# A change to a kernel

A Trainium2 kernel in raw Bass. Each change is traced through the code before it is run; then its result is given, and at the end why.

## The inputs

From the reference program:

~~~python
D_MODEL = 1024
BATCH = 1
SEQ = 256
DEPTH = 2
MIX_WIDTH = D_MODEL
GDN_HEADS = 4
GDN_HEAD_DIM = 128
GDN_WIDTH = GDN_HEADS * GDN_HEAD_DIM
GDN_CONV = 4
GDN_CHUNK = 64
NSA_HEADS = 8
NSA_KV_HEADS = 2
NSA_HEAD_DIM = 64
NSA_WIDTH = NSA_HEADS * NSA_HEAD_DIM
NSA_KV_WIDTH = NSA_KV_HEADS * NSA_HEAD_DIM
CMP_LEN = 32
CMP_STRIDE = 16
CMP_HIDDEN = 2 * NSA_HEAD_DIM
SEL_BLOCK = 64
N_SELECT = 16
WINDOW = 512
Q_BLOCK = 128
ROPE_THETA = 500000.0
ROT_DIM = NSA_HEAD_DIM // 4
D_FF = 2816
N_ADA = 9
NORM_EPS = 1e-6
IN_SIZES = (3 * GDN_WIDTH, GDN_WIDTH, GDN_HEADS, GDN_HEADS,
            NSA_WIDTH, NSA_KV_WIDTH, NSA_KV_WIDTH, NSA_KV_WIDTH,
            NSA_KV_WIDTH, NSA_KV_WIDTH, NSA_KV_WIDTH, 3 * NSA_HEADS)
IN_WIDTH = sum(IN_SIZES)
DEPTH_2 = 1
MLA_HEADS = 8
QK_NOPE = 64
QK_ROPE = 32
V_DIM = 64
Q_LORA = 384
KV_LORA = 256
ROPE_BASE = 10000.0
MLA_OUT = MLA_HEADS * V_DIM
RWKV_HEADS = 8
RWKV_HEAD = 64
RWKV_DIM = RWKV_HEADS * RWKV_HEAD
DECAY_LORA = 64
N_DIR = 2
def setup_inputs(seed=0):
    out = dict(first_inputs(seed))
    for name, value in second_inputs(seed + 1).items():
        if name != "x":
            out[name + "_2"] = value
    return out
def setup_inputs(seed=0):
    import zlib
    import numpy as np
    out = dict(_drawn_inputs(seed))
    spreads = {}
    factors = {'gdn_norm_g': 4.202,
     'cmp_pe_k': 4.237,
     'nsa_norm_g': 3.153,
     'norm_mix_g_2': 3.089,
     'q_norm_g_2': 8.0,
     'kv_norm_g_2': 4.82,
     'k_k_2': 25.93,
     'k_a_2': 2.877,
     'lnx_g_2': 43.56,
     'lnx_b_2': 58.6,
     'gate_b_2': 24.249,
     'router_expert_b_2': 51.6,
     'norm_final_g_2': 7.913,
     'norm_ffn_g_2': 8.0,
     'router_group_b_2': 8.0}
    for name, (base, spread) in spreads.items():
        noise = np.random.default_rng([zlib.crc32(name.encode()), seed]).standard_normal(out[name].shape)
        drawn = base * np.exp(spread * noise) if base else spread * noise
        out[name] = __import__('jax').numpy.asarray(drawn.astype(out[name].dtype))
    for name, factor in factors.items():
        out[name] = (out[name] * factor).astype(out[name].dtype)
    return out
~~~

## The kernel

This version passes the check below. Parts that the changes do not touch are left out, as marked.

~~~python
from contextlib import ExitStack
import numpy as np
import concourse.bass as bass
from concourse import mybir
F32 = mybir.dt.float32
I32 = mybir.dt.int32
ALU = mybir.AluOpType
ACT = mybir.ActivationFunctionType
AX_X = mybir.AxisListType.X
P = 128
D = 1024
KT = D // P
T = 256
TT = T // P
DEPTH = 2
D_FF = 2816
FT = D_FF // P
GDN_H = 4
NSA_R = 4
# ... lines 20 to 26 stand in the diff
BIG = 1e30
RING = 12
CHUNK = 1024
ADA = 72
ADA_FRONT = 2 * KT
FFN = 3 * FT
MIX = 27
INV_LEVELS = 7
GATES_EARLY = 7
STREAM = {}
_at = 0
STREAM["ada"] = _at
_at += ADA_FRONT
for _l in range(DEPTH):
    for _name, _n in (("ffn0", FFN), ("mix", MIX), ("cmp", 8), ("mixout", 8), ("ffn1", FFN)):
# ... lines 42 to 51 stand in the diff
def pairs_before(call):
    return sum(n for _, _, n in ADA_CALLS[1:call]) // 2
def pairs_in_slot(call, s):
    return sum(len(range(s, n // 2, ADA_SLOTS)) for _, _, n in ADA_CALLS[1:call])
BY_DVE = (0, 4)
NORMS_SHIFTED = (0, 1, 2, 3, 4, 5)
NORMS_TO_H = (0, 1, 2, 3, 4, 5, 7, 8)
def h_tile_of(n, k):
    by_act = [t for t in range(KT) if t not in BY_DVE]
    earlier = [m for m in NORMS_TO_H if m < n]
    if n in NORMS_SHIFTED and k in by_act:
        return "h_tile_act", len(by_act) * len(earlier) + by_act.index(k) + 1
    before = sum(len(BY_DVE) if m in NORMS_SHIFTED else KT for m in earlier)
    return "h_tile_dve", before + (BY_DVE.index(k) if n in NORMS_SHIFTED else k) + 1
PARAMS = {}
# ... lines 67 to 77 left out
N_PARAMS = _at
CONSTS = {}
_at = 0
# ... lines 81 to 94 stand in the diff
    t = {}
    t["ident"] = (i == j)
    t["ones"] = np.ones((P, P))
# ... lines 98 to 106 left out
    for name, block in (("perm_nsa", 64), ("perm_mla", 32)):
        half = 8 if block == 64 else 16
# ... lines 109 to 119 left out
    t["half_pi"] = np.full((P, 1), np.pi / 2)
    t["one"] = np.ones((P, 1))
    q = np.arange(T).reshape(TT, P).T[:, :, None]
# ... lines 123 to 129 stand in the diff
            b = 1 << level
            m = (i // (2 * b) == j // (2 * b)) & (i // b % 2 == 0) & (j // b % 2 == 1)
            masks.append(m if direction == 0 else m.T)
# ... lines 133 to 138 left out
def pack(x):
    f = np.float32
    def col_tiles(w):
        k, n = w.shape
        return w.reshape(k // P, P, n // P, P).transpose(2, 1, 0, 3).reshape(n // P, P, k)
    stream = np.zeros((N_CHUNKS + DEPTH * ADA - ADA_FRONT, P, CHUNK), f)
    def put(at, chunks):
        stream[at:at + len(chunks)] = chunks
    def swiglu(at, gate, up, down):
        n = len(gate)
        g = np.array([0] + [2 + 3 * i for i in range(n - 1)])
        o = np.array([4 + 3 * i for i in range(n - 1)] + [3 * n - 1])
        stream[at + g], stream[at + g + 1], stream[at + o] = gate, up, down
# ... lines 152 to 155 left out
    for l in range(DEPTH):
# ... lines 157 to 162 left out
        cols = [w[:, 0:2048], w[:, 2056:2568][:, nsa_q]]
# ... lines 164 to 182 left out
    wa = np.concatenate([x["w_up_2"][0].reshape(P, 512), x["a_up_2"][0].reshape(P, 512)], 1)
    gu = np.concatenate([x["g_up_2"][0], np.zeros((P, 512), f)], 1)
    put(STREAM["up"], np.stack([wa, gu]))
# ... lines 186 to 193 stand in the diff
        return np.broadcast_to(np.ascontiguousarray(v).reshape(1, -1), (P, v.size))
    two = lambda v: np.concatenate([v, v], -1)
# ... lines 196 to 212 left out
    }
    params = np.concatenate([np.asarray(p[n], f).reshape(P, -1) for n in PARAMS], 1)
# ... lines 215 to 223 stand in the diff
        if name not in sems:
            sems[name] = ctx.enter_context(nc.semaphore(name))
        return sems[name]
    def sb(name, shape, dt=F32):
        return ctx.enter_context(nc.sbuf_tensor(name, shape, dt))
    ring = sb("ring", [P, RING, 8, P])
    par = sb("par", [P, N_PARAMS])
    cst = sb("cst", [P, N_CONSTS])
    xt = sb("xt", [P, KT, T])
    h = sb("h", [P, KT, T])
    sq = sb("sq", [P, KT, T])
# ... lines 235 to 239 left out
    cond = sb("cond", [P, KT])
    cos_t = sb("cos_t", [P, T])
    sin_t = sb("sin_t", [P, T])
# ... lines 243 to 249 stand in the diff
    mod_rows = arena[:, 20000:20512]
    cond_chunk = cond[:, :].unsqueeze(1).unsqueeze(3).broadcast_to((P, 2, KT, P))
    ps = ctx.enter_context(nc.psum_tensor("ps", [P, 8, 512], F32))
    def bank(b, *dims):
        v = ps[:, b, :]
        if len(dims) == 2:
            return v[:, 0:dims[0] * dims[1]].rearrange("p (a b) -> p a b", b=dims[1])
        if len(dims) == 3:
            return v[:, 0:dims[0] * dims[1] * dims[2]].rearrange("p (a b c) -> p a b c", b=dims[1], c=dims[2])
        return v[:, 0:dims[0]] if dims else v
    def const(name, *dims):
        at, n = CONSTS[name]
        v = cst[:, at:at + n]
        if len(dims) == 2:
            return v.rearrange("p (a b) -> p a b", b=dims[1])
        return v
    def param(name, at=0, n=None):
        first, width = PARAMS[name]
        return par[:, first + at:first + at + (width if n is None else n)]
    ident, ones, block_ones = const("ident"), const("ones"), const("block_ones")
    eps_c = const("eps")
# ... lines 271 to 276 stand in the diff
        def __init__(self, eng, name):
            self.eng, self.sem, self.n = eng, S(name), 0
        def __call__(self, ins):
            self.n += 1
            ins.then_inc(self.sem, 1)
            self.eng.wait_ge(self.sem, self.n)
    steps = {}
    def own(eng, name):
        if name not in steps:
            steps[name] = Steps(eng, name)
        return steps[name]
    def bc(v, n, axis=1):
        shape = list(v.shape)
        shape.insert(axis, n)
        return v.unsqueeze(axis).broadcast_to(tuple(shape))
    def setup_act(act):
        act.dma_start(par[:, :], params).then_inc(S("tables_loaded"), 16)
        act.dma_start(cst[:, 0:N_EARLY], consts[:, 0:N_EARLY]).then_inc(S("tables_loaded"), 16)
        act.dma_start(xt[:, :, :], x_t).then_inc(S("x_loaded"), 16)
# ... lines 296 to 305 left out
        own_dve = own(dve, "dve_step")
# ... lines 307 to 332 left out
    def stream_sp(sp):
        for s in range(RING):
            sp.dma_start(ring[:, s], weights[s].rearrange("p (k n) -> p k n", n=P)).then_inc(landed[s], 16)
        turns = N_CHUNKS // RING
        with sp.Fori(1, turns) as turn:
            for s in range(RING):
                sp.wait_ge(S("chunk_used"), RING * turn + (s + 1 - RING))
                sp.dma_start(ring[:, s], weights[bass.ds(RING * turn + s, 1)].rearrange("a p (k n) -> p (a k) n", n=P))\
                  .then_inc(landed[s], 16)
# ... lines 342 to 347 stand in the diff
            for g in range(4):
                i = STREAM["ada"] + 2 * k + g // 2
                if g % 2 == 0:
                    wait_chunk(pe, i)
                cols = chunk(i).rearrange("p a n -> p (a n)")[:, (g % 2) * 512:(g % 2 + 1) * 512]
                mm = pe.matmul(ps[32 * g:32 * g + 32, 7, :], cond[:, k:k + 1].broadcast_to((P, 32)), cols,
                               start=(k == 0), stop=(k == KT - 1))
                if g % 2 == 1:
                    mm.then_inc(S("chunk_used"), 1)
# ... lines 357 to 368 left out
        first = N_CHUNKS + 2 * pairs_before(call)
# ... lines 370 to 391 left out
    def ada_pair_dve(dve, call, q, turn=None):
        before = pairs_before(call)
        at = 0 if turn is None else turn
# ... lines 395 to 400 left out
        into = ada_acc[:, 2 * q:2 * q + 2] if turn is None else ada_acc[:, bass.ds(turn * (2 * ADA_SLOTS) + 2 * q, 2)]
        dve.tensor_reduce(into, ada_scaled.rearrange("p a k n -> p a n k"), AX_X, ALU.add).then_inc(S("ada_reduced"), 1)
    def mod_dve(dve, call):
        own_dve = own(dve, "dve_step")
        l, at, width = ADA_CALLS[call]
# ... lines 406 to 452 left out
        own_dve = own(dve, "dve_step")
# ... lines 454 to 469 left out
    def wait_h(eng, n, k=None):
# ... lines 471 to 476 left out
    def ffn_pe(pe, n, first, base, norm, ada_call=None):
        per = RING // 3
        def up(f, turn=0):
            gate, value, _ = ffN_CHUNKS(first, f, n)
            for half, i in enumerate((gate, value)):
                wait_chunk(pe, i, turn)
                for k in range(KT):
                    if f == 0 and half == 0:
                        wait_h(pe, norm, k)
                    mm = pe.matmul(bank(4 + f % 2, 2, T)[:, half], chunk(i)[:, k], h[:, k],
                                   start=(k == 0), stop=(k == KT - 1))
                mm.then_inc(S("chunk_used"), 1)
        def down(f, turn=0):
            i = ffN_CHUNKS(first, f, n)[2]
            wait_chunk(pe, i, turn)
            for k in range(KT):
                mm = pe.matmul(bank(k // 2, 2, T)[:, k % 2], chunk(i)[:, k], hidden[:, f % 2],
                               start=(f == 0 and k % 2 == 0), stop=(f == n - 1), skip_group_check=True)
                if f == n - 1 and k in (1, 3, 5):
                    mm.then_inc(S("down_bank"), 1)
            mm.then_inc(S("chunk_used"), 1)
        up(0)
        up(1)
        pe.wait_ge(S("hidden_ready"), base + 1)
        down(0)
        turns = (n - 2) // per
        with pe.Fori(0, turns) as turn:
            for s in range(1, per + 1):
                up(s + 1, turn)
                pe.wait_ge(S("hidden_ready"), turn * per + (base + s + 1))
                down(s, turn)
        for s in range(turns * per + 1, n - 1):
            up(s + 1)
            pe.wait_ge(S("hidden_ready"), base + s + 1)
            down(s)
        if ada_call is not None:
            ada_sums_pe(pe, ada_call)
        pe.wait_ge(S("hidden_ready"), base + n)
        down(n - 1)
    def ffn_act(act, n, first, base):
        def gate(f, turn=None):
            at = 0 if turn is None else turn
            act.wait_ge(S("chunk_used"), 6 * at + ffN_CHUNKS(first, f, n)[1] + 1)
            if f >= 2:
                act.wait_ge(S("hidden_ready"), 2 * at + (base + f - 1))
            act.activation(silu_gate[:, f % 2], bank(4 + f % 2, 2, T)[:, 0], ACT.Silu).then_inc(S("silu_ready"), 1)
        gate(0)
        gate(1)
# ... lines 525 to 546 stand in the diff
            product(f)
            for _ in range(front[f]):
                ada_pair_dve(dve, ada_call, q)
# ... lines 550 to 562 left out
        for b in range(4):
            if b < 3:
                dve.wait_ge(S("down_bank"), 3 * ffn_call + b + 1)
            else:
# ... lines 567 to 576 stand in the diff
        v = arena[:, at:at + n]
        names = "abcd"[:len(dims)]
        if len(dims) == 1:
            return v
        return v.rearrange(f"p ({' '.join(names)}) -> p {' '.join(names)}", **dict(zip(names[1:], dims[1:])))
# ... lines 582 to 584 left out
    def inv_pool(pool, call, direction, lt_ready):
        base = 2 * INV_LEVELS * call
        pool.wait_ge(S("consts_loaded"), 16)
        for level in range(INV_LEVELS):
            for b in range(2):
                if level == 0:
                    pool.wait_ge(S("lt_ready"), lt_ready - 1 + b)
                elif level == 1:
                    pool.wait_ge(S("x_updated"), base + b + 1)
# ... lines 594 to 597 left out
    def inv_pe(pe, call):
        base = 2 * INV_LEVELS * call
# ... lines 600 to 620 left out
    def inv_act(act, call):
        base = 2 * INV_LEVELS * call
# ... lines 623 to 627 left out
    def inv_dve(dve, call):
        base = 2 * INV_LEVELS * call
# ... lines 630 to 665 left out
        first = STREAM["mix", l]
# ... lines 667 to 694 left out
    def compress_pe(pe, l):
        first = STREAM["cmp", l]
        for n, win in enumerate((win_v, win_k)):
            pe.wait_ge(S("windows_ready"), 2 * l + n + 1)
            for c in range(4):
                wait_chunk(pe, first + 4 * n + c)
                for g in range(2):
                    half = slice(64 * g, 64 * g + 64)
# ... lines 703 to 716 left out
    def mix_act(act, l):
        first = STREAM["mix", l]
# ... lines 719 to 755 left out
        for g in range(2):
            half = slice(64 * g, 64 * g + 64)
# ... lines 758 to 760 left out
        own_dve = own(dve, "dve_step")
# ... lines 762 to 885 left out
        own_dve = own(dve, "dve_step")
# ... lines 887 to 898 left out
            own_dve(dve.tensor_tensor(beta_mask[:, c], bank(beta_b, 4, P), bc(const("strict"), 4), ALU.mult))
# ... lines 900 to 928 left out
        base = 16 * l
# ... lines 930 to 978 left out
        base = 16 * l
# ... lines 980 to 1013 left out
        own_dve = own(dve, "dve_step")
        base = 16 * l
# ... lines 1016 to 1033 left out
        causal = const("causal", TT, T)
# ... lines 1035 to 1069 left out
    def back_dve(dve, first, call, gate_col=None):
# ... lines 1071 to 1086 left out
        first = STREAM["mla"]
# ... lines 1088 to 1096 left out
        for n, (mean, tiles) in enumerate((("mean_q", range(0, 3)), ("mean_kv", range(3, 5)))):
            for k in tiles:
                mm = pe.matmul(bank(n, T), const(mean), sq[:, k], start=(k == tiles[0]), stop=(k == tiles[-1]))
        mm = pe.matmul(bank(3, T), const("perm_mla"), lat[:, 5], start=True, stop=True)
# ... lines 1101 to 1103 left out
        for name, at, parts, evac in (("uq", 0, 3, 6), ("ukv", 3, 2, 14)):
# ... lines 1105 to 1167 left out
        first = STREAM["mla"]
# ... lines 1169 to 1205 left out
        own_dve = own(dve, "dve_step")
# ... lines 1207 to 1270 left out
    def rwkv_pe(pe):
        first = STREAM["rwkv"]
# ... lines 1273 to 1291 left out
        up = STREAM["up"]
        wait_chunk(pe, up)
        for d in range(2):
# ... lines 1295 to 1315 left out
            for s in range(2):
# ... lines 1317 to 1349 left out
                for hd in range(8):
                    ct = hd // 2
                    cols = slice(ct * P, (ct + 1) * P)
# ... lines 1353 to 1374 left out
        first = STREAM["rwkv"]
# ... lines 1376 to 1427 left out
    def rwkv_dve(dve):
        own_dve = own(dve, "dve_step")
# ... lines 1430 to 1458 left out
        for d in range(2):
# ... lines 1460 to 1474 left out
            into = bonus if d == 0 else b_hat
# ... lines 1476 to 1530 left out
    def merge_pe(pe):
        first = STREAM["gate_late"]
        pe.wait_ge(S("head_std"), 3 * DEPTH + 3)
        for j in range(16 - GATES_EARLY):
# ... lines 1535 to 1538 left out
            mm.then_inc(S("chunk_used"), 1)
        pe.wait_ge(S("rwkv_out"), 1)
        for n, (name, src) in enumerate((("br_mla", o_mla), ("br_rwkv", yw))):
            for j in range(KT):
                i = STREAM[name] + j // 2
                pe.wait_ge(S("branch_evac"), max(KT * n + j - 3, 0))
# ... lines 1545 to 1548 left out
                mm.then_inc(S("branch_tile" if j % 2 == 0 else "chunk_used"), 1)
        pe.wait_ge(S("branch_evac"), 2 * KT)
        back_pe(pe, STREAM["out"], DEPTH, sq)
    def merge_act(act):
        for j in range(16 - GATES_EARLY):
# ... lines 1554 to 1559 stand in the diff
        for n, name in enumerate(("br_mla", "br_rwkv")):
            for j in range(KT):
                if j % 2 == 0:
                    dve.wait_ge(S("branch_tile"), 4 * n + j // 2 + 1)
                else:
                    dve.wait_ge(S("chunk_used"), STREAM[name] + j // 2 + 1)
                if n == 0:
                    dve.tensor_tensor(sq[:, j], bank(4 + j % 4, T), gate_tile(j), ALU.mult).then_inc(S("branch_evac"), 1)
                else:
# ... lines 1569 to 1615 stand in the diff
        def first_largest(values, n, top, eq, at, idx, hot):
            own_dve(dve.tensor_reduce(top, values, AX_X, ALU.max))
            own_dve(dve.tensor_tensor(eq, values, bc(top, n, axis=2), ALU.is_equal))
# ... lines 1619 to 1649 stand in the diff
            stream_sp(sp)
            for b in range(4):
                sp.wait_ge(S("x_ready"), 4 * (3 * DEPTH + 3) + b + 1)
                sp.dma_start(out[:, 2 * b:2 * b + 2], xt[:, 2 * b:2 * b + 2, :]).then_inc(S("out_stored"), 16)
            sp.wait_ge(S("out_stored"), 64)
        @block.tensor
        def _(pe):
# ... lines 1657 to 1673 left out
            mla_pe(pe)
            rwkv_pe(pe)
# ... lines 1676 to 1682 stand in the diff
            setup_act(act)
            for l in range(DEPTH):
# ... lines 1685 to 1696 left out
            mla_act(act)
            rwkv_act(act)
# ... lines 1699 to 1705 stand in the diff
            for l in range(DEPTH):
                ada_pool(pool, 2 * l + 1)
                inv_pool(pool, l, 0, gdn_lt(l) + 2)
                if l + 1 < DEPTH:
                    ada_pool(pool, 2 * l + 2)
# ... lines 1711 to 1716 stand in the diff
            for l in range(DEPTH):
                norm_dve(dve, 3 * l, mod_a[:, 0], mod[:, 0:KT], ada_call=0 if l == 0 else None)
                ffn_dve(dve, FT, STREAM["ffn0", l], 2 * l * FT, mod_g[:, 0], 2 * l, ada_call=2 * l + 1)
# ... lines 1720 to 1728 left out
            mla_dve(dve)
            rwkv_dve(dve)
# ... lines 1731 to 1744 stand in the diff
    build(nc, *args)
    r = run_bass_kernel_spmd(nc, [{f"in_{n}": packed[n] for n in names}], core_ids=[0])
    return np.ascontiguousarray(r.results[0]["out_t"].transpose(2, 1, 0)).reshape(1, T, D)
~~~

## The check

Each version is built for the chip and then run in the instruction-level simulator with its race detector on. The run must end, and the outputs must be finite and agree with the reference within bounds. A version can fail by a data race, a semaphore race, a deadlock, NaN or inf, wrong values, a read of memory that it has not written, or a refusal by the build. The simulator fills memory that was never written with NaN and refuses most reads of bytes that still belong to an earlier tile.

## Change 1, to the kernel above

~~~diff
--- before.py
+++ after.py
@@ -20,7 +20,9 @@
 CMP_LEN, CMP_STRIDE = 32, 16
 N_CMP = (T - CMP_LEN) // CMP_STRIDE + 1
 N_EXP, N_GRP, D_EXP = 32, 4, 256
-ET = N_EXP * D_EXP // P
+QUAD, SLOTS = 4, 32
+QUADS, OVER = N_EXP // QUAD, 4
+PIECES = 6
 EPS = 1e-6
 LNX_EPS = 64e-5
 KAPPA = float(np.exp(np.float32(-0.5)))
@@ -42,10 +44,13 @@
         STREAM[_name, _l] = _at
         _at += _n
 for _name, _n in (("mla", 6), ("uq", 3), ("ukv", 3), ("rwkv", 15), ("gate", GATES_EARLY), ("up", 2), ("gate_late", 16 - GATES_EARLY),
-                  ("br_mla", 4), ("br_rwkv", 4), ("out", 8), ("moe", 3 * ET)):
+                  ("br_mla", 4), ("br_rwkv", 4), ("out", 8)):
     STREAM[_name] = _at
     _at += _n
 N_CHUNKS = _at
+N_MOE = (QUADS - 1) * QUAD * PIECES
+MOE_ORDER = (("expert", 0), ("expert", 1), ("expert", 2), ("over", 0), ("expert", 3), ("expert", 4), ("over", 1),
+             ("expert", 5), ("over", 2), ("expert", 6), ("over", 3), ("expert", 7))
 ADA_CALLS = ((0, 0, ADA_FRONT), (0, ADA_FRONT, ADA - ADA_FRONT), (1, 0, ADA // 3), (1, ADA // 3, ADA - ADA // 3))
 ADA_PLANS = {1: ((2, 2), 8), 2: ((2, 1), 3), 3: ((2, 1), 7)}
 ADA_SLOTS = 3
@@ -81,14 +86,16 @@
 for _name, _n in (
     ("ident", P), ("ones", P), ("mean_d", P), ("inv_freq", 1), ("eps", 1), ("lnx_eps", 1), ("half_pi", 1), ("one", 1),
     ("mean_gdn", P), ("block_ones", P), ("block_mean", P),
-    ("mean_q", P), ("mean_kv", P), ("triu", P), ("cum_mask", P), ("strict", P), ("perm_nsa", P), ("perm_mla", P),
-    ("causal", TT * T), ("cmp_mask", TT * 16), ("iota", 36),
+    ("mean_q", P), ("mean_kv", P), ("triu", P), ("cum_mask", P), ("perm_nsa", P), ("perm_mla", P),
+    ("causal", TT * T), ("cmp_mask", TT * 16),
     ("inv_masks", 2 * INV_LEVELS * P), ("cos_mla", T), ("sin_mla", T), ("wkv_masks", 2 * 3 * P),
+    ("strict", P), ("iota", P), ("iota_p", 1), ("thresholds", T // SLOTS - 1),
 ):
     CONSTS[_name] = (_at, _n)
     _at += _n
 N_CONSTS = _at
 N_EARLY = CONSTS["mean_gdn"][0]
+N_TEMPS = CONSTS["strict"][0] - N_EARLY
 def constants():
     f = np.float32
     i, j = np.arange(P)[:, None], np.arange(P)[None, :]
@@ -123,7 +130,9 @@
     t["causal"] = np.where(np.arange(T)[None, None, :] <= q, 0.0, -BIG)
     end = np.arange(16) * CMP_STRIDE + CMP_LEN - 1
     t["cmp_mask"] = np.where((end <= q) & (np.arange(16) < N_CMP), 0.0, -BIG)
-    t["iota"] = np.broadcast_to(np.arange(36), (P, 36))
+    t["iota"] = np.broadcast_to(np.arange(P), (P, P))
+    t["iota_p"] = np.arange(P)[:, None]
+    t["thresholds"] = np.broadcast_to(SLOTS * np.arange(1, T // SLOTS), (P, T // SLOTS - 1))
     masks = []
     for direction in range(2):
         for level in range(INV_LEVELS):
@@ -186,8 +195,9 @@
     for name, w in (("br_mla", x["w_br_mla_2"][0]), ("br_rwkv", x["w_br_rwkv_2"][0])):
         put(STREAM[name], w.reshape(4, P, 4, 2, P).transpose(2, 1, 3, 0, 4).reshape(4, P, CHUNK))
     put(STREAM["out"], col_tiles(x["w_out_2"][0]))
-    experts = [np.concatenate([col_tiles(x[n][0, e]) for e in range(N_EXP)]) for n in ("w1_2", "w3_2")]
-    swiglu(STREAM["moe"], experts[0], experts[1], x["w2_2"][0].reshape(ET, P, D))
+    up = np.concatenate([x["w1_2"][0], x["w3_2"][0]], 2).reshape(N_EXP, KT, P, 2 * D_EXP).transpose(0, 2, 1, 3)
+    down = x["w2_2"][0].reshape(N_EXP, D_EXP // P, P, D).transpose(0, 2, 1, 3)
+    experts = np.concatenate([up.reshape(N_EXP * P, KT * 2 * D_EXP), down.reshape(N_EXP * P, -1)], 1).astype(f)
     def feat(v):
         return np.ascontiguousarray(v).reshape(-1, P).T
     def rows(v):
@@ -215,9 +225,9 @@
     assert params.shape == (P, N_PARAMS)
     x_t = x["x"].reshape(T, KT, P).transpose(2, 1, 0)
     pos = np.broadcast_to(x["positions"].reshape(1, T).astype(np.int32), (P, T))
-    return {"weights": stream, "params": params, "consts": constants(),
+    return {"weights": stream, "experts": np.ascontiguousarray(experts), "params": params, "consts": constants(),
             "x_t": np.ascontiguousarray(x_t), "pos": np.ascontiguousarray(pos)}
-def build(nc, weights, params, consts, x_t, pos, out):
+def build(nc, weights, experts, params, consts, x_t, pos, out):
     ctx = ExitStack()
     sems = {}
     def S(name):
@@ -243,7 +253,7 @@
     silu_gate = sb("silu_gate", [P, 2, T])
     hidden = sb("hidden", [P, 2, T])
     hid_raw = sb("hid_raw", [P, 2, T])
-    arena = sb("arena", [P, 23700])
+    arena = sb("arena", [P, QUAD * PIECES * CHUNK])
     ada_pair = arena[:, 0:6 * CHUNK].rearrange("p (s a k n) -> p s a k n", s=ADA_SLOTS, a=2, n=P)
     ada_scaled = arena[:, 6 * CHUNK:8 * CHUNK].rearrange("p (a k n) -> p a k n", a=2, n=P)
     ada_acc = arena[:, 8 * CHUNK:8 * CHUNK + (ADA - ADA_FRONT) * P].rearrange("p (j n) -> p j n", n=P)
@@ -271,6 +281,8 @@
     landed = [S(f"chunk_landed{i}") for i in range(RING)]
     def chunk(i):
         return ring[:, i % RING]
+    def flat_chunk(i):
+        return chunk(i).rearrange("p a n -> p (a n)")
     def wait_chunk(eng, i, turn=0):
         eng.wait_ge(landed[i % RING], 16 * (i // RING + 1) + 16 * turn)
     class Steps:
@@ -342,6 +354,13 @@
         for i in range(turns * RING, N_CHUNKS):
             sp.wait_ge(S("chunk_used"), i + 1 - RING)
             sp.dma_start(chunk(i), weights[i].rearrange("p (k n) -> p k n", n=P)).then_inc(landed[i % RING], 16)
+        with sp.Fori(0, QUADS - 1) as quad:
+            for i in range(QUAD * PIECES):
+                piece, e = i // QUAD, i % QUAD
+                sp.wait_ge(S("chunk_used"), quad * (QUAD * PIECES) + (N_CHUNKS + i + 1 - RING))
+                sp.dma_start(flat_chunk(N_CHUNKS + i),
+                             experts[bass.ds(quad * (QUAD * P) + (QUAD + e) * P, P), piece * CHUNK:(piece + 1) * CHUNK])\
+                  .then_inc(landed[(N_CHUNKS + i) % RING], 16)
     def ada_front_pe(pe):
         pe.wait_ge(S("cond_ready"), 1)
         for k in range(KT):
@@ -525,22 +544,14 @@
         with act.Fori(0, (n - 2) // 2) as turn:
             gate(2, turn)
             gate(3, turn)
-    def ffn_dve(dve, n, first, base, gate_col, ffn_call, weight=None, ada_call=None):
+    def ffn_dve(dve, n, first, base, gate_col, ffn_call, ada_call=None):
         def product(f, turn=None):
             at = 0 if turn is None else turn
             dve.wait_ge(S("silu_ready"), 2 * at + (base + f + 1))
             if f >= 2:
                 dve.wait_ge(S("chunk_used"), 6 * at + ffN_CHUNKS(first, f - 2, n)[2] + 1)
             up = bank(4 + f % 2, 2, T)[:, 1]
-            if weight is None:
-                dve.tensor_tensor(hidden[:, f % 2], silu_gate[:, f % 2], up, ALU.mult).then_inc(S("hidden_ready"), 1)
-                return
-            dve.tensor_tensor(hid_raw[:, f % 2], silu_gate[:, f % 2], up, ALU.mult).then_inc(S("hid_raw"), 1)
-            dve.wait_ge(S("hid_raw"), 2 * at + (f + 1))
-            w = weight[:, f // 2, :] if turn is None else weight[:, bass.ds(turn + f // 2, 1), :].rearrange("p a t -> p (a t)")
-            dve.tensor_tensor(hidden[:, f % 2], hid_raw[:, f % 2], w, ALU.mult).then_inc(S("hidden_ready"), 1)
-        if weight is not None:
-            dve.wait_ge(S("weight_rows"), N_EXP // 2)
+            dve.tensor_tensor(hidden[:, f % 2], silu_gate[:, f % 2], up, ALU.mult).then_inc(S("hidden_ready"), 1)
         front, turns = ((0, 0), 0) if ada_call is None else ADA_PLANS[ada_call]
         q = 0
         for f in range(2):
@@ -567,10 +578,7 @@
                 dve.wait_ge(S("chunk_used"), first + 3 * n)
             for k in (2 * b, 2 * b + 1):
                 into = bank(b, 2, T)[:, k % 2]
-                if gate_col is None:
-                    last = dve.tensor_tensor(xt[:, k], into, xt[:, k], ALU.add)
-                else:
-                    last = dve.scalar_tensor_tensor(xt[:, k], into, gate_col[:, k:k + 1], xt[:, k], ALU.mult, ALU.add)
+                last = dve.scalar_tensor_tensor(xt[:, k], into, gate_col[:, k:k + 1], xt[:, k], ALU.mult, ALU.add)
             last.then_inc(S("x_ready"), 1)
     def place(at, *dims):
         n = int(np.prod(dims))
@@ -1554,6 +1562,11 @@
             act.wait_ge(S("chunk_used"), STREAM["gate_late"] + j + 1)
             act.activation(gate_tile(GATES_EARLY + j), bank(j % 4, T), ACT.Sigmoid, bias=param("gate_b", GATES_EARLY + j, 1))\
                .then_inc(S("gate_evac"), 1)
+        act.wait_ge(S("branch_evac"), 2 * KT)
+        for piece in range(PIECES):
+            act.dma_start(region[:, :, piece * CHUNK:(piece + 1) * CHUNK],
+                          experts[0:QUAD * P, piece * CHUNK:(piece + 1) * CHUNK].rearrange("(e p) n -> p e n", p=P))\
+               .then_inc(S(f"region_landed{region_sem(piece)}"), 16)
     def merge_dve(dve):
         own_dve = own(dve, "dve_step")
         dve.wait_ge(S("gate_evac"), 16 - GATES_EARLY)
@@ -1569,47 +1582,64 @@
                     own_dve(dve.tensor_tensor(mixed_part[:, j % 2], bank(4 + j % 4, T), gate_tile(KT + j), ALU.mult))
                     dve.tensor_tensor(sq[:, j], sq[:, j], mixed_part[:, j % 2], ALU.add).then_inc(S("branch_evac"), 1)
         back_dve(dve, STREAM["out"], DEPTH)
-    weight_rows = place(0, N_EXP, T)
-    logit_t = place(8192, T)
-    logits, shown = place(8448, TT, 36), place(8520, TT, 4)
-    g_eq, g_at, g_hot, g_pen = (place(8528 + 8 * n, TT, 4) for n in range(4))
-    e_masked, e_eq, e_at, e_hot1, e_hot2, e_weight = (place(8560 + 64 * n, TT, 32) for n in range(6))
-    g_max, g_idx, g_sum, m1, m2, e_idx, e_gap, e_exp, e_w1, e_w2 = (place(8944 + 2 * n, TT) for n in range(10))
-    weight_t = place(9000, T)
+    region = arena[:, :].rearrange("p (e n) -> p e n", e=QUAD)
+    REGION_FIRST = (16, 16, 32, 32)
+    def region_sem(piece):
+        return piece if piece < 2 else piece // 2 + 1
+    def late(at, *dims):
+        n = int(np.prod(dims))
+        assert at + n <= N_TEMPS
+        v = cst[:, N_EARLY + at:N_EARLY + at + n]
+        names = "abcd"[:len(dims)]
+        if len(dims) == 1:
+            return v
+        return v.rearrange(f"p ({' '.join(names)}) -> p {' '.join(names)}", **dict(zip(names[1:], dims[1:])))
+    logits, shown = late(0, TT, 36), late(72, TT, 4)
+    g_eq, g_at, g_hot, g_pen = (late(80 + 8 * n, TT, 4) for n in range(4))
+    e_masked, e_eq, e_at, hot, e_pos, e_pos_v, e_weight = (late(112 + 64 * n, TT, 32) for n in range(7))
+    e_hot, e_part = late(560, 2, TT, 32), late(688, 2, TT, 32)
+    g_max, g_idx, g_sum, m1, m2, e_idx, e_gap, e_exp, e_w1 = (late(816 + 2 * n, TT) for n in range(9))
+    e_w = late(836, 2, TT)
+    spare, spare_sum, spare_end = late(840, N_EXP, T // SLOTS - 1), late(1064, N_EXP), late(1096, N_EXP)
+    before, after = late(1128, QUAD * OVER, N_EXP), late(1640, QUAD * OVER)
+    row_f, row = late(1656, QUAD * OVER), late(1672, QUAD * OVER).bitcast(I32)
+    over_at, over_at_quad = late(1688, 2, TT), late(1692, OVER, 2, TT)
+    slot_hot, slot_w = late(1708, 2, TT, P), late(2220, 2, TT, P)
+    slot_part = late(2732, TT, P)
+    to_tok = late(2988, 2, T)
+    h_tok = sq[:, :, :].rearrange("p a t -> p (a t)").rearrange("p (t d) -> p t d", t=TT)
+    x_slot = h[:, 0:4, :].rearrange("p a (b s) -> p (a b) s", s=P)
+    y_slot = h[:, 4:8, :].rearrange("p a t -> p (a t)")
+    hid_slot, hid_feat = hidden[:, 0], hid_raw[:, 0].rearrange("p (a s) -> p a s", s=P)
+    LOGITS_DONE, H_TURNED, POS_DONE = 1, 1, 6
+    GROUP_ARG, HOT_READY, GAP_READY, ROWS_READY = 1, 2, 3, 4
+    H_TOK, GROUP_EXP, GAP_EXP = 4, 5, 6
     def route_pe(pe):
         for k in range(KT):
             wait_h(pe, 8, k)
-            mm = pe.matmul(ps[0:36, 0, 0:T], param("router_w", 36 * k, 36), h[:, k], start=(k == 0), stop=(k == KT - 1))
-        mm.then_inc(S("logits_done"), 1)
-        pe.wait_ge(S("logits_t"), 1)
+            for t in range(TT):
+                mm = pe.matmul(ps[:, t, 0:36], h[:, k, t * P:(t + 1) * P], param("router_w", 36 * k, 36), start=(k == 0), stop=(k == KT - 1))
+        mm.then_inc(S("route_by_pe"), 1)
         for t in range(TT):
-            mm = pe.transpose(bank(1, TT, 36)[:, t], logit_t[0:36, t * P:(t + 1) * P], ident[0:36, 0:36])
-        mm.then_inc(S("logits_turned"), 1)
-        pe.wait_ge(S("weights_ready"), 1)
+            for b in range(2):
+                for k in range(4):
+                    mm = pe.transpose(bank(4 + 2 * t + b, 4, P)[:, k], h[:, 4 * b + k, t * P:(t + 1) * P], ident)
+                mm.then_inc(S("route_by_pe"), 1)
+        pe.wait_ge(S("route_by_dve"), HOT_READY)
+        pe.matmul(ps[:, 2, 0:32], const("strict"), hot[:, 0], start=True, stop=True)
+        pe.matmul(ps[:, 2, 32:64], const("strict"), hot[:, 1], start=True, stop=False)
+        pe.matmul(ps[:, 2, 32:64], ones, hot[:, 0], start=False, stop=True)
         for t in range(TT):
-            mm = pe.transpose(ps[0:N_EXP, 2, t * P:(t + 1) * P], e_weight[:, t, :], ident)
-        mm.then_inc(S("weights_turned"), 1)
-        pe.wait_ge(S("weights_t"), 1)
-        for n in range(N_EXP // 2):
-            if n >= 4:
-                pe.wait_ge(S("weight_rows"), n - 3)
-            for e in range(2):
-                one_hot = ident[0:N_EXP, 2 * n + e:2 * n + e + 1].broadcast_to((N_EXP, P))
-                mm = pe.matmul(bank(4 + n % 4, 2, T)[:, e], one_hot, weight_t[0:N_EXP, :], start=True, stop=True)
-            mm.then_inc(S("weight_rows_done"), 1)
-        pe.wait_ge(S("weight_rows"), N_EXP // 2)
+            mm = pe.matmul(ps[:, 3, 0:32], ones, hot[:, t], start=(t == 0), stop=(t == TT - 1))
+        mm.then_inc(S("route_by_pe"), 1)
     def route_act(act):
-        act.wait_ge(S("logits_done"), 1)
-        act.activation(logit_t[0:36, :], ps[0:36, 0, 0:T], ACT.Copy).then_inc(S("logits_t"), 1)
-        act.wait_ge(S("group_arg"), 1)
-        act.activation(shown[:, :, :], shown[:, :, :], ACT.Exp).then_inc(S("group_exp"), 1)
-        act.wait_ge(S("gap_ready"), 1)
-        act.activation(e_exp, e_gap, ACT.Exp).then_inc(S("gap_exp"), 1)
-        act.wait_ge(S("weights_turned"), 1)
-        act.activation(weight_t[0:N_EXP, :], ps[0:N_EXP, 2, 0:T], ACT.Copy).then_inc(S("weights_t"), 1)
-        for n in range(N_EXP // 2):
-            act.wait_ge(S("weight_rows_done"), n + 1)
-            act.activation(weight_rows[:, 2 * n:2 * n + 2, :], bank(4 + n % 4, 2, T), ACT.Copy).then_inc(S("weight_rows"), 1)
+        for b in range(4):
+            act.wait_ge(S("route_by_pe"), H_TURNED + b + 1)
+            act.activation(h_tok[:, b // 2, (b % 2) * 512:(b % 2 + 1) * 512], bank(4 + b), ACT.Copy).then_inc(S("route_by_act"), 1)
+        act.wait_ge(S("route_by_dve"), GROUP_ARG)
+        act.activation(shown[:, :, :], shown[:, :, :], ACT.Exp).then_inc(S("route_by_act"), 1)
+        act.wait_ge(S("route_by_dve"), GAP_READY)
+        act.activation(e_exp, e_gap, ACT.Exp).then_inc(S("route_by_act"), 1)
     def route_dve(dve):
         own_dve = own(dve, "dve_step")
         iota = const("iota")
@@ -1619,31 +1649,224 @@
             own_dve(dve.scalar_tensor_tensor(at, eq, -1000.0, bc(iota[:, 0:n], TT), ALU.mult, ALU.add))
             own_dve(dve.tensor_reduce(idx, at, AX_X, ALU.min))
             own_dve(dve.tensor_tensor(hot, at, bc(idx, n, axis=2), ALU.is_equal))
-        dve.wait_ge(S("logits_turned"), 1)
-        own_dve(dve.tensor_tensor(logits[:, :, :], bank(1, TT, 36), bc(param("router_b"), TT), ALU.add))
-        groups, experts = logits[:, :, 0:N_GRP], logits[:, :, N_GRP:36]
+        dve.wait_ge(S("route_by_pe"), LOGITS_DONE)
+        own_dve(dve.tensor_tensor(logits[:, :, :], ps[:, 0:2, 0:36], bc(param("router_b"), TT), ALU.add))
+        groups, by_expert = logits[:, :, 0:N_GRP], logits[:, :, N_GRP:36]
         first_largest(groups, N_GRP, g_max, g_eq[:, :, :], g_at[:, :, :], g_idx, g_hot[:, :, :])
-        dve.tensor_tensor(shown[:, :, :], groups, bc(g_max, N_GRP, axis=2), ALU.subtract).then_inc(S("group_arg"), 1)
+        dve.tensor_tensor(shown[:, :, :], groups, bc(g_max, N_GRP, axis=2), ALU.subtract).then_inc(S("route_by_dve"), 1)
         own_dve(dve.tensor_scalar(g_pen[:, :, :], g_hot[:, :, :], 1.0, BIG, ALU.subtract, ALU.mult))
         per = N_EXP // N_GRP
         for t in range(TT):
-            last = dve.tensor_tensor(e_masked[:, t].rearrange("p (g e) -> p g e", e=per), experts[:, t].rearrange("p (g e) -> p g e", e=per),
+            last = dve.tensor_tensor(e_masked[:, t].rearrange("p (g e) -> p g e", e=per), by_expert[:, t].rearrange("p (g e) -> p g e", e=per),
                                      bc(g_pen[:, t], per, axis=2), ALU.add)
         own_dve(last)
-        first_largest(e_masked[:, :, :], N_EXP, m1, e_eq[:, :, :], e_at[:, :, :], e_idx, e_hot1[:, :, :])
-        own_dve(dve.scalar_tensor_tensor(e_masked[:, :, :], e_hot1[:, :, :], -BIG, e_masked[:, :, :], ALU.mult, ALU.add))
-        first_largest(e_masked[:, :, :], N_EXP, m2, e_eq[:, :, :], e_at[:, :, :], e_idx, e_hot2[:, :, :])
-        dve.tensor_tensor(e_gap, m2, m1, ALU.subtract).then_inc(S("gap_ready"), 1)
-        dve.wait_ge(S("group_exp"), 1)
+        first_largest(e_masked[:, :, :], N_EXP, m1, e_eq[:, :, :], e_at[:, :, :], e_idx, e_hot[:, 0])
+        own_dve(dve.scalar_tensor_tensor(e_masked[:, :, :], e_hot[:, 0], -BIG, e_masked[:, :, :], ALU.mult, ALU.add))
+        first_largest(e_masked[:, :, :], N_EXP, m2, e_eq[:, :, :], e_at[:, :, :], e_idx, e_hot[:, 1])
+        dve.tensor_tensor(hot[:, :, :], e_hot[:, 0], e_hot[:, 1], ALU.add).then_inc(S("route_by_dve"), 1)
+        dve.tensor_tensor(e_gap, m2, m1, ALU.subtract).then_inc(S("route_by_dve"), 1)
+        dve.wait_ge(S("route_by_dve"), HOT_READY)
+        dve.wait_ge(S("route_by_act"), GROUP_EXP)
         own_dve(dve.tensor_reduce(g_sum, shown[:, :, :], AX_X, ALU.add))
-        dve.wait_ge(S("gap_exp"), 1)
+        dve.wait_ge(S("route_by_act"), GAP_EXP)
         own_dve(dve.tensor_scalar(e_w1, e_exp, 1.0, None, ALU.add))
         own_dve(dve.tensor_tensor(e_w1, e_w1, g_sum, ALU.mult))
-        own_dve(dve.reciprocal(e_w1, e_w1))
-        own_dve(dve.tensor_tensor(e_w2, e_w1, e_exp, ALU.mult))
-        dve.tensor_tensor(e_hot1[:, :, :], e_hot1[:, :, :], bc(e_w1, N_EXP, axis=2), ALU.mult)
-        own_dve(dve.tensor_tensor(e_hot2[:, :, :], e_hot2[:, :, :], bc(e_w2, N_EXP, axis=2), ALU.mult))
-        dve.tensor_tensor(e_weight[:, :, :], e_hot1[:, :, :], e_hot2[:, :, :], ALU.add).then_inc(S("weights_ready"), 1)
+        own_dve(dve.reciprocal(e_w[:, 0], e_w1))
+        own_dve(dve.tensor_tensor(e_w[:, 1], e_w[:, 0], e_exp, ALU.mult))
+        own_dve(dve.tensor_tensor(e_part[:, :, :, :], e_hot[:, :, :, :], bc(e_w[:, :, :], N_EXP, axis=3), ALU.mult))
+        dve.tensor_tensor(e_weight[:, :, :], e_part[:, 0], e_part[:, 1], ALU.add)
+        dve.wait_ge(S("route_by_pe"), POS_DONE)
+        own_dve(dve.scalar_tensor_tensor(e_pos[:, :, :], bank(2, TT, N_EXP), 1.0, hot[:, :, :], ALU.add, ALU.mult))
+        slots_dve(dve, 0)
+        slots_dve(dve, 1)
+        own_dve(dve.tensor_tensor(spare[:, :, :], bc(ps[:, 3, 0:N_EXP], T // SLOTS - 1, axis=2), bc(const("thresholds"), N_EXP), ALU.is_gt))
+        own_dve(dve.tensor_reduce(spare_sum, spare[:, :, :], AX_X, ALU.add))
+        own_dve(dve.tensor_tensor_scan(spare_end, ones[:, 0:N_EXP], spare_sum, 0.0, ALU.mult, ALU.add))
+        own_dve(dve.tensor_tensor(before[:, :, :], bc(spare_end, QUAD * OVER), bc(iota[:, 0:QUAD * OVER], N_EXP, axis=2), ALU.is_le))
+        own_dve(dve.tensor_reduce(after, before[:, :, :], AX_X, ALU.add))
+        own_dve(dve.tensor_scalar(row_f, after, float(P), const("iota_p"), ALU.mult, ALU.add))
+        dve.tensor_copy(row, row_f).then_inc(S("route_by_dve"), 1)
+        own_dve(dve.tensor_tensor(spare_end, spare_end, spare_sum, ALU.subtract))
+        own_dve(dve.tensor_scalar(spare_end, spare_end, float(SLOTS), float(-SLOTS - 1), ALU.mult, ALU.add))
+        dve.tensor_tensor(e_pos_v[:, :, :], e_pos[:, :, :], bc(spare_end, TT), ALU.add)
+        own_dve(dve.tensor_scalar(e_eq[:, :, :], e_pos[:, :, :], SLOTS + 0.5, -1e6, ALU.is_lt, ALU.mult))
+        own_dve(dve.tensor_tensor(e_pos_v[:, :, :], e_pos_v[:, :, :], e_eq[:, :, :], ALU.add))
+        own_dve(dve.tensor_tensor(e_part[:, :, :, :], e_hot[:, :, :, :], bc(e_pos_v[:, :, :], 2), ALU.mult))
+        own_dve(dve.tensor_reduce(over_at[:, :, :], e_part[:, :, :, :], AX_X, ALU.add))
+        for j in range(OVER):
+            last = dve.tensor_scalar(over_at_quad[:, j], over_at[:, :, :], float(-P * j), None, ALU.add)
+        own_dve(last)
+    def slots_dve(dve, n):
+        own_dve = own(dve, "dve_step")
+        iota = const("iota")
+        kind, q = MOE_ORDER[n]
+        hot_n, w_n = slot_hot[:, n % 2], slot_w[:, n % 2]
+        if kind == "expert":
+            by_slot = lambda v: v.rearrange("p t (e s) -> p t e s", s=SLOTS)
+            mine = slice(QUAD * q, QUAD * (q + 1))
+            places = iota[:, 1:SLOTS + 1].unsqueeze(1).unsqueeze(1).broadcast_to((P, TT, QUAD, SLOTS))
+            own_dve(dve.tensor_tensor(by_slot(hot_n), bc(e_pos[:, :, mine], SLOTS, axis=3), places, ALU.is_equal))
+            dve.tensor_tensor(by_slot(w_n), by_slot(hot_n), bc(e_weight[:, :, mine], SLOTS, axis=3), ALU.mult).then_inc(S("slots_ready"), 1)
+            return
+        for t in range(TT):
+            first, second = over_at_quad[:, q, 0, t:t + 1], over_at_quad[:, q, 1, t:t + 1]
+            dve.tensor_scalar(hot_n[:, t], iota, first, None, ALU.is_equal)
+            dve.tensor_scalar(w_n[:, t], iota, first, e_w[:, 0, t:t + 1], ALU.is_equal, ALU.mult)
+            last = dve.tensor_scalar(slot_part[:, t], iota, second, e_w[:, 1, t:t + 1], ALU.is_equal, ALU.mult)
+        own_dve(last)
+        for t in range(TT):
+            dve.scalar_tensor_tensor(hot_n[:, t], iota, over_at_quad[:, q, 1, t:t + 1], hot_n[:, t], ALU.is_equal, ALU.add)
+        dve.tensor_tensor(w_n, w_n, slot_part[:, :, :], ALU.add).then_inc(S("slots_ready"), 1)
+    def in_region(n):
+        return MOE_ORDER[n][0] == "over" or MOE_ORDER[n][1] == 0
+    def expert_piece(n, piece, e):
+        kind, q = MOE_ORDER[n]
+        if in_region(n):
+            return region[:, e, piece * CHUNK:(piece + 1) * CHUNK]
+        return flat_chunk(N_CHUNKS + (q - 1) * QUAD * PIECES + piece * QUAD + e)
+    def wait_piece(pe, n, piece, e):
+        kind, q = MOE_ORDER[n]
+        if kind == "over":
+            pe.wait_ge(S(f"region_landed{e}"), REGION_FIRST[e] + 16 * (q + 1))
+        elif q == 0:
+            pe.wait_ge(S(f"region_landed{region_sem(piece)}"), REGION_FIRST[region_sem(piece)])
+        else:
+            wait_chunk(pe, N_CHUNKS + (q - 1) * QUAD * PIECES + piece * QUAD + e)
+    def region_count(n):
+        return sum(in_region(m) for m in range(n + 1))
+    def wait_up(eng, n):
+        if in_region(n):
+            eng.wait_ge(S("region_up"), region_count(n))
+        else:
+            eng.wait_ge(S("chunk_used"), N_CHUNKS + (MOE_ORDER[n][1] - 1) * QUAD * PIECES + 4 * QUAD)
+    def wait_down(eng, n):
+        if in_region(n):
+            eng.wait_ge(S("region_used"), region_count(n))
+        else:
+            eng.wait_ge(S("chunk_used"), N_CHUNKS + MOE_ORDER[n][1] * QUAD * PIECES)
+    def over_pool(pool):
+        pool.wait_ge(S("route_by_dve"), ROWS_READY)
+        for j in range(OVER):
+            pool.wait_ge(S("region_used"), j + 1)
+            for e in range(QUAD):
+                pool.indirect_dma_start(region[:, e, :], None, experts[:, :],
+                                        bass.IndirectOffsetOnAxis(ap=row[:, QUAD * j + e:QUAD * j + e + 1], axis=0),
+                                        bounds_check=N_EXP * P - 1, oob_is_err=False).then_inc(S(f"region_landed{e}"), 16)
+    def moe_pe(pe):
+        last = len(MOE_ORDER) - 1
+        def gather(n):
+            pe.wait_ge(S("slots_ready"), n + 1)
+            if n == 0:
+                pe.wait_ge(S("route_by_act"), H_TOK)
+            elif n >= 2:
+                pe.wait_ge(S("y_slot"), 2 * (n - 1))
+            for k in range(KT):
+                for t in range(TT):
+                    mm = pe.matmul(bank(6 + k // 4, 4, P)[:, k % 4], h_tok[:, t, k * P:(k + 1) * P], slot_hot[:, n % 2, t],
+                                   start=(t == 0), stop=(t == TT - 1))
+                if k % 4 == 3:
+                    mm.then_inc(S("gathered"), 1)
+        def up(n):
+            if n >= 1:
+                pe.wait_ge(S("hidden_ready"), 4 * FT + n)
+            pe.wait_ge(S("x_slot"), 2 * (n + 1))
+            for k in range(KT):
+                for e in range(QUAD):
+                    if k % 2 == 0:
+                        wait_piece(pe, n, k // 2, e)
+                    cols = slice((k % 2) * 512, (k % 2 + 1) * 512)
+                    mm = pe.matmul(ps[32 * e:32 * e + 32, 4, :], x_slot[:, k, SLOTS * e:SLOTS * (e + 1)], expert_piece(n, k // 2, e)[:, cols],
+                                   start=(k == 0), stop=(k == KT - 1))
+                    if k % 2 == 1 and not in_region(n):
+                        mm.then_inc(S("chunk_used"), 1)
+            if in_region(n):
+                mm.then_inc(S("region_up"), 1)
+        def turn(n):
+            pe.wait_ge(S("hidden_ready"), 4 * FT + n + 1)
+            if n >= 1:
+                pe.wait_ge(S("hid_feat"), n)
+            for j in range(2):
+                mm = pe.transpose(ps[:, 5, j * P:(j + 1) * P], hid_slot[:, j * P:(j + 1) * P], ident)
+            mm.then_inc(S("hid_turned"), 1)
+            if n >= 1:
+                pe.wait_ge(S("to_tok"), n)
+            for t in range(TT):
+                mm = pe.transpose(ps[:, 5, T + t * P:T + (t + 1) * P], slot_w[:, n % 2, t], ident)
+            mm.then_inc(S("w_turned"), 1)
+        def down(n):
+            pe.wait_ge(S("hid_feat"), n + 1)
+            if n < last:
+                pe.wait_ge(S("x_slot"), 2 * (n + 2))
+            for j in range(2):
+                for half in range(2):
+                    for e in range(QUAD):
+                        if half == 0:
+                            wait_piece(pe, n, 4 + j, e)
+                        mm = pe.matmul(ps[32 * e:32 * e + 32, 6 + half, :], hid_feat[:, j, SLOTS * e:SLOTS * (e + 1)],
+                                       expert_piece(n, 4 + j, e)[:, half * 512:(half + 1) * 512], start=(j == 0), stop=(j == 1))
+                        if half == 1 and not in_region(n):
+                            mm.then_inc(S("chunk_used"), 1)
+                    if j == 1 and half == 0:
+                        mm.then_inc(S("y_half"), 1)
+            if in_region(n):
+                mm.then_inc(S("region_used"), 1)
+        def combine(n):
+            pe.wait_ge(S("to_tok"), n + 1)
+            pe.wait_ge(S("y_slot"), 2 * (n + 1))
+            for k in range(KT):
+                mm = pe.matmul(bank(k // 2, 2, T)[:, k % 2], y_slot[:, k * P:(k + 1) * P], to_tok[:, n % 2],
+                               start=(n == 0 and k % 2 == 0), stop=(n == last), skip_group_check=True)
+                if n == last and k % 2 == 1:
+                    mm.then_inc(S("down_bank"), 1)
+        gather(0)
+        for n in range(last + 1):
+            up(n)
+            if n < last:
+                gather(n + 1)
+            turn(n)
+            if n >= 1:
+                combine(n - 1)
+            down(n)
+        combine(last)
+    def moe_act(act):
+        last = len(MOE_ORDER) - 1
+        def x_evac(n):
+            act.wait_ge(S("gathered"), 2 * n + 1)
+            act.activation(x_slot[:, 0:4], bank(6, 4, P), ACT.Copy).then_inc(S("x_slot"), 1)
+        x_evac(0)
+        for n in range(last + 1):
+            wait_up(act, n)
+            if n >= 1:
+                act.wait_ge(S("hidden_ready"), 4 * FT + n)
+            act.activation(silu_gate[:, 0], ps[:, 4, 0:T], ACT.Silu).then_inc(S("silu_ready"), 1)
+            if n < last:
+                x_evac(n + 1)
+            act.wait_ge(S("hid_turned"), n + 1)
+            act.activation(hid_feat, bank(5, 4, P)[:, 0:2], ACT.Copy).then_inc(S("hid_feat"), 1)
+            act.wait_ge(S("y_half"), n + 1)
+            act.activation(y_slot[:, 0:512], bank(6), ACT.Copy).then_inc(S("y_slot"), 1)
+    def moe_dve(dve):
+        last = len(MOE_ORDER) - 1
+        def x_evac(n):
+            dve.wait_ge(S("gathered"), 2 * n + 2)
+            dve.tensor_copy(x_slot[:, 4:8], bank(7, 4, P)).then_inc(S("x_slot"), 1)
+        x_evac(0)
+        for n in range(last + 1):
+            dve.wait_ge(S("silu_ready"), 4 * FT + n + 1)
+            if n >= 1:
+                dve.wait_ge(S("hid_turned"), n)
+            dve.tensor_tensor(hid_slot, silu_gate[:, 0], ps[:, 4, T:2 * T], ALU.mult).then_inc(S("hidden_ready"), 1)
+            if n < last:
+                x_evac(n + 1)
+            dve.wait_ge(S("w_turned"), n + 1)
+            dve.tensor_copy(to_tok[:, n % 2], ps[:, 5, T:2 * T]).then_inc(S("to_tok"), 1)
+            if n + 2 <= last:
+                slots_dve(dve, n + 2)
+            wait_down(dve, n)
+            dve.tensor_copy(y_slot[:, 512:1024], bank(7)).then_inc(S("y_slot"), 1)
+        for b in range(4):
+            dve.wait_ge(S("down_bank"), 3 * 4 + b + 1)
+            dve.tensor_tensor(xt[:, 2 * b:2 * b + 2, :], bank(b, 2, T), xt[:, 2 * b:2 * b + 2, :], ALU.add).then_inc(S("x_ready"), 1)
     with nc.Block() as block:
         @block.sync
         def _(sp):
@@ -1676,7 +1899,7 @@
             merge_pe(pe)
             norm_pe(pe, 8)
             route_pe(pe)
-            ffn_pe(pe, ET, STREAM["moe"], 4 * FT, 8)
+            moe_pe(pe)
             norm_pe(pe, 9)
         @block.scalar
         def _(act):
@@ -1699,7 +1922,7 @@
             merge_act(act)
             norm_act(act, 8)
             route_act(act)
-            ffn_act(act, ET, STREAM["moe"], 4 * FT)
+            moe_act(act)
             norm_act(act, 9)
         @block.gpsimd
         def _(pool):
@@ -1711,6 +1934,7 @@
             for d in range(2):
                 for s in range(2):
                     inv_pool(pool, wkv_call(d, s), d, 2 * wkv_call(d, s) + 2)
+            over_pool(pool)
         @block.vector
         def _(dve):
             setup_dve(dve)
@@ -1731,14 +1955,14 @@
             merge_dve(dve)
             norm_dve(dve, 8, param("norm_ffn_g"))
             route_dve(dve)
-            ffn_dve(dve, ET, STREAM["moe"], 4 * FT, None, 4, weight_rows)
+            moe_dve(dve)
             norm_dve(dve, 9, param("norm_final_g"), into=xt)
 def kernel(**inputs):
     import concourse.bacc as bacc
     from concourse.bass_utils import run_bass_kernel_spmd
     packed = pack({k: np.asarray(v) for k, v in inputs.items()})
     nc = bacc.Bacc("TRN2", target_bir_lowering=False, num_devices=1)
-    names = ("weights", "params", "consts", "x_t", "pos")
+    names = ("weights", "experts", "params", "consts", "x_t", "pos")
     args = [nc.dram_tensor(f"in_{n}", packed[n].shape, mybir.dt.from_np(packed[n].dtype), kind="ExternalInput").ap()
             for n in names]
     args.append(nc.dram_tensor("out_t", (P, KT, T), F32, kind="ExternalOutput").ap())
~~~

### Trace

1. Hunks in order.
 - Constants: `ET` goes; `QUAD, SLOTS = 4, 32`, `QUADS, OVER = 8, 4` and `PIECES = 6` arrive.
 - "moe" leaves the stream; `MOE_ORDER` has 12 entries.
 - `cst` is reordered, with strict and iota last, and `N_TEMPS` is new.
 - `pack` and `build` gain `experts`.
 - `arena` grows to 24576 columns.
 - `stream_sp` gains a Fori over `experts`.
 - `ffn_dve` loses its weight branches.
 - `merge_act` loads `region` over `arena`.
 - `late` places scratch over `cst`.
 - Route is rewritten on banks 0-7.
 - `slots_dve`, `over_pool`, `moe_pe`, `moe_act` and `moe_dve` are new, with semaphores `slots_ready`, `gathered`, `x_slot`, `hid_turned`, `hid_feat`, `w_turned`, `to_tok`, `y_half`, `y_slot`, `region_*`.

2. Sizes of `late`. `N_TEMPS` = 384+768+512+32+1792+512+768 = 4768. Seven blocks of 64 from 112 end at 560; `e_hot` ends at 688, `e_part` at 816, `e_w` at 840, `spare` at 1064, `before` at 1640, `over_at_quad` at 1708, `slot_part` at 2988 and `to_tok` at 3500. Nothing overlaps and the assert holds. `strict`, `iota`, `iota_p` and `thresholds` lie beyond the scratch. Their loads are in left-out lines. Growth is 3504 bytes of arena plus 400 of `cst`; the full sum cannot be formed.

3. Expert layout. Up is 8*512 = 4096 columns and down is 2*1024 = 2048, so a row has 6144 = `PIECES*CHUNK`. Piece k//2 at (k%2)*512 holds row tile k, with w1 in columns 0:256 and w3 in 256:512. `moe_act` applies Silu to 0:T and `moe_dve` multiplies by T:2T. These agree.

4. Ring. `N_CHUNKS` = 16+350+61 = 427. The static tail ends at 426. Trip quad=0, i=0 waits `chunk_used` >= 416 and fills slot 7; `wait_chunk(427)` asks 16*36, the 36th load of slot 7. Quad=1 starts at 451, again slot 7, because 24 is a multiple of 12. The last chunk is 498. `up(n)` increments at odd k in order (piece, e), 16 times, and `down(n)` adds 8. `wait_up` and `wait_down` ask for +16 and +24. The counts close.

5. Does the region load overwrite live arena data? It waits `act.wait_ge(S("branch_evac"), 2 * KT)`, which follows every visible branch read. `back_dve` is left out, so its reads are not judged. Pieces signal semaphores 0,1,2,2,3,3, so first totals are 16,16,32,32, equal to `REGION_FIRST`. Overflow load j waits `region_used` >= j+1: 1 after entry 0, 2 after over 0, up to 4. `wait_piece` asks `REGION_FIRST[e] + 16 * (q + 1)`, a full count with only one load pending per semaphore.

6. Route. `route_by_pe` becomes 1 after the logits, 2..5 after the four transpose banks and 6 after the ranks; ACT waits 2..5 and DVE waits 6. `route_by_act` reaches 4, 5, 6 and `route_by_dve` 1, 2, 3, 4, as named. In bank 2 the first group is finished before the second group's start clears bits, so its data remain. `h_tok` over `sq` is written after the PE transposes, which queue behind the `back_pe` matmuls that read `sq`.

7. Arithmetic. `spare_sum` = ceil(count/32)-1. With 512 assignments its total stays below 16, so 16 overflow tiles suffice. Unused tiles give row >= 4096, beyond `bounds_check`, with `oob_is_err=False`; `region` then keeps finite earlier weights, multiplied by zero slots. For rank 33, `e_pos_v` = 33+32*start-33, the first slot of the spare tile. Ranks are unique whichever triangle `strict` is. Values close.

8. First trips of `moe_pe`. `gather(0)` waits `slots_ready` >= 1 and `H_TOK`, so banks 6 and 7 are evacuated. `up(0)` waits `x_slot` >= 2. Its four column tiles write distinct quadrants of bank 4; the Trainium skill's PSUM page puts the zero region at bank × quadrant, so each start clears only its own. `gather(1)` reuses banks 6 and 7 after that wait. Middle trip n=5: `gather(6)` waits `y_slot` >= 10, evacuations 0..4, and `down(5)` waits `x_slot` >= 14. At n=11 `down` follows `combine(10)`, which waited `y_slot` >= 22. Banks 6 and 7 are guarded per bank.

9. Buffer reuse. `slots_dve(n+2)` follows `w_turned` n+1, after both reads of slot pair n%2. `to_tok[n%2]` is rewritten only after `turn(n)`, behind `combine(n-2)`. `hid_feat` n is read in `down(n)` before `turn(n+1)`. `y_slot` n is written after `down(n)` begins, behind `combine(n-1)`. No SBUF race is found. DVE at n needs only turn(n) and down(n), whose waits rest on earlier steps, so no cycle appears.

10. Bank 5 carries two things. `turn(n)` transposes `hid_slot` into columns 0:256, then `mm.then_inc(S("hid_turned"), 1)`. Next comes `if n >= 1: pe.wait_ge(S("to_tok"), n)`, then transposes of `slot_w` into `ps[:, 5, T + t * P:...]`. Could the start of `turn(n)` meet DVE's read of trip n-1? It waits `hidden_ready` 4*FT+n+1, and that product sits behind DVE's `to_tok` copy. That side is ordered.

11. The middle of `turn(n)`: does anything hold the second pair until ACT has read the first? ACT waits `hid_turned` >= n+1 and runs `act.activation(hid_feat, bank(5, 4, P)[:, 0:2], ACT.Copy)`, reading all partitions of bank 5. At n=0 PE has no wait at all between the pairs. At n=1 it waits `to_tok` >= 1, which step 10 shows already met. `hid_feat` >= n+1 is first awaited in `down(n)`, after the `slot_w` transposes. So a PE write and an ACT read of bank 5, same quadrants, are unordered on every trip. The increment that releases ACT comes just as PE proceeds, so overlap is likely.

12. A second pair there: DVE waits only `w_turned` >= n+1 for `dve.tensor_copy(to_tok[:, n % 2], ps[:, 5, T:2 * T])`. No wait orders it with ACT's `hid_feat` copy. The Trainium skill's PSUM page says any two engines on one bank × quadrant at once raise a collision, disjoint columns and two reads included. Disjoint columns do not save either pair.

13. Remainder. `combine` starts banks 0-3 after DVE finished route reads of them. `down_bank` stands at 12 before the last combine and DVE asks 13..16, one whole bank each. `x_ready` gains four.

14. Weighing: counts, layout and SBUF reuse hold; unseen space and arena readers remain small risks. The first fault met is bank 5 in `turn(0)`, where PE writes while ACT reads with no wait between. Its visibility depends on the detector treating a bank as the unit. The forecast is a PSUM bank conflict, reported as a race.

Verdict before the run: it fails with a data race (chance of passing: 42 in 100).

### Result

The version failed with a data race.

~~~text
PsumBankConflict: PSUM bank conflict (core 0): Activation READ(ps) and the earlier PE WRITE(ps) both use PSUM bank 5, partitions 0-31, and nothing orders them: the earlier instruction is PE instruction #5561 and engine Activation is only synchronized with PE instructions through #5559.
Prior Instruction I-5567 :  PE Matmult out=[dt.float32@ps_set+2944:[[4096, 128], [1, 128]]] in=[dt.float32@cst_set:[[5421, 128], [1, 128]], dt.float32@cst_set+2737:[[5421, 128], [1, 128]]] start_tensor_calc=True stop_tensor_calc=True is_transpose=True tile_size=(128, 128) tile_position=(0, 0)  update:S[w_turned]++1
Current Instruction I-8027 : ACT Activation wait:S[hid_turned]>=1 out=[dt.float32@hid_raw_set:[[512, 128], [1, 256]]] in=[dt.float32@ps_set+2560:[[4096, 128], [1, 256]], 0, 1, 0] func=ActivationFunctionType.Copy  update:S[hid_feat]++1
~~~

## Trying a fix

Step 11 found it: PE's `w_turned` transpose writes `ps_set+2944`, bank 5 column 384, while ACT's `hid_feat` copy reads from 2560, synchronized only through #5559, not #5561. PE must await that copy between the pairs, which also orders step 12's DVE read.

~~~diff
--- before.py
+++ after.py
@@ -1785,10 +1785,9 @@
             pe.wait_ge(S("hidden_ready"), 4 * FT + n + 1)
             if n >= 1:
-                pe.wait_ge(S("hid_feat"), n)
+                pe.wait_ge(S("to_tok"), n)
             for j in range(2):
                 mm = pe.transpose(ps[:, 5, j * P:(j + 1) * P], hid_slot[:, j * P:(j + 1) * P], ident)
             mm.then_inc(S("hid_turned"), 1)
-            if n >= 1:
-                pe.wait_ge(S("to_tok"), n)
+            pe.wait_ge(S("hid_feat"), n + 1)
             for t in range(TT):
                 mm = pe.transpose(ps[:, 5, T + t * P:T + (t + 1) * P], slot_w[:, n % 2, t], ident)
~~~

Bank 5 now passes from the `hid_slot` transposes to ACT, the `slot_w` transposes, DVE, and the next trip. ACT's copy needs only `hid_turned` n+1 and `gather(n + 1)`, both issued before the new wait, so no cycle forms. No count changes. Later trips, the indirect loads and the final values have not been shown to pass, and left-out readers of `arena` or `cst` could still expose a second fault; a pass is more likely. Chance of passing: 79 in 100.

The patched version stopped with an error in the simulator.

~~~text
RuntimeError: Attempt to update semaphore #209 region_landed0 in software dma but it must start at 0 and instead its value is 16
~~~

### A second try, on top of the first

The bank 5 fault is gone; the first patch was right, and a fault it hid now shows. `merge_act` issues the first `region` loads from ACT and raises `region_landed0` to 16. `over_pool` then issues `indirect_dma_start` from the Pool queue, a software DMA, on that same semaphore. The message demands 0 at its start and finds 16. The change's line in `over_pool` sets this off, and it also reuses `region_landed1` to `region_landed3`. Pool's loads need a semaphore that ACT never raised. One suffices: load j issues four DMAs only after `region_used` j+1, so 64*(j+1) is a full count and nothing later is in flight. Four would also do, but the semaphore total rests on left-out lines, so one is the smaller demand.

~~~diff
--- before.py
+++ after.py
@@ -1728,5 +1728,5 @@
         kind, q = MOE_ORDER[n]
         if kind == "over":
-            pe.wait_ge(S(f"region_landed{e}"), REGION_FIRST[e] + 16 * (q + 1))
+            pe.wait_ge(S("over_landed"), 16 * QUAD * (q + 1))
         elif q == 0:
             pe.wait_ge(S(f"region_landed{region_sem(piece)}"), REGION_FIRST[region_sem(piece)])
@@ -1752,5 +1752,5 @@
                 pool.indirect_dma_start(region[:, e, :], None, experts[:, :],
                                         bass.IndirectOffsetOnAxis(ap=row[:, QUAD * j + e:QUAD * j + e + 1], axis=0),
-                                        bounds_check=N_EXP * P - 1, oob_is_err=False).then_inc(S(f"region_landed{e}"), 16)
+                                        bounds_check=N_EXP * P - 1, oob_is_err=False).then_inc(S("over_landed"), 16)
     def moe_pe(pe):
         last = len(MOE_ORDER) - 1
~~~

`over_landed` starts at 0 and is raised only by Pool; PE asks 64, 128, 192 and 256 before the overflow entries, each a full count. Entry 0 still waits for all four `region_landed` semaphores before `region_used` lets Pool overwrite `region`. One semaphore more should fit. The remaining risks are the indirect load itself, its out-of-range rows, and final values that no run has reached yet; a pass remains more likely. Chance of passing: 76 in 100.

The patched version passed the check.

The pass confirms the new order in bank 5 and the fresh semaphore in the simulator; the patched version was not run on a chip. Both faults are cured. While both results share bank 5 and ACT is released before the second pair is written, a wait between the transpose pairs is required. The single `over_landed` semaphore orders more than needed: the first overflow matmul awaits four loads, not only its own. In the first try, the sentence that ACT's copy needs only `hid_turned` and `gather(n + 1)` is false: `wait_up` and, from n=1, the wait on `hidden_ready` also precede that copy. PE has issued `up(n)` and has itself awaited a higher `hidden_ready` count by then, so there is still no cycle.

## Why change 1 failed

The deciding rule is the one quoted in step 12: two engines must not be in one bank × quadrant at once, and disjoint columns do not help. Before the change these lines did not exist; the old feed-forward code wrote `hidden` straight from DVE and put no transposes in a bank that ACT was reading. By the same rule a chip is harmed too if the accesses overlap: `PSUM_COLLISION`, status 1004 and wrong read data. This was not run on a chip.

The second fault has its own rule. The Trainium skill's DMA page asks for a dedicated semaphore that is 0 at first DMA use, and the simulator enforces a start at 0 for software DMA. The full counts in `REGION_FIRST[e] + 16 * (q + 1)` are sound as arithmetic, but they add a Pool queue's loads to a semaphore that ACT's loads had already raised. Correct totals do not meet a rule about the starting value.

The trace in hindsight. The forecast was right, by the right cause. Step 11 decided it: nothing holds the second transpose pair until ACT has read bank 5, and n=0 has no wait at all. Recounted, 4768 scratch columns, 427 chunks, the first wait of 416 and the `y_slot` totals hold. One number in step 4 is false: the Fori makes `QUADS - 1` = 7 trips of 24 chunks, so the last chunk is 427+168-1 = 594, not 498. The forecast does not rest on it. In step 7, ceil(count/32)-1 is false for an expert with no tokens, where the code gives 0 and not -1; the bound of fewer than 16 spare tiles still holds. In step 9, "needs only turn(n) and down(n)" leaves out DVE's waits on `silu_ready` and on `gathered` for the next entry; both rest on work that PE issues before `turn(n)`, so the finding of no cycle stands.

Step 5 counted the `region_landed` totals rightly but did not ask which queues raise them. ACT's loads and Pool's indirect loads shared them, and that was the second fault, met once bank 5 was mended.

The first result settles step 14's doubt: the detector does treat the bank × quadrant as the unit. Step 12's second pair follows from the code, but no message names it; in the patched version `w_turned` comes after ACT's copy, so DVE's read does too. The remark in step 11 that overlap is likely was a guess. Steps 2 and 5 left the SBUF sum and `back_dve` open because lines are left out; the patched version's pass shows no fault from either.

To carry over. When two results for different engines share one PSUM bank in the same quadrant and the first reader is released before the second result is written, check that the producer waits for that reader before it writes the second result, even in disjoint columns. A wait tied to the other reader's previous trip does not supply that order. For each DMA semaphore, check also which queues raise it: a software DMA must find it at 0 at first use, however well the totals add up.
